# A change to a kernel

A Trainium2 kernel in Tile for eight cores. Each change is traced through the code before it is run; then its result is given, and at the end why.

## The inputs

From the reference program:

~~~python
D_MODEL = 1024
BATCH = 1
SEQ = 1024
DEPTH = 1
DEC_BATCH = 1
DEC_SEQ = 512
PAST_LEN = 128
N_META = 16
N_HEADS = 16
N_KV_HEADS = 4
HEAD_DIM = 64
GQA_GROUP = N_HEADS // N_KV_HEADS
ATTN_WIDTH = N_HEADS * HEAD_DIM
KV_WIDTH = N_KV_HEADS * HEAD_DIM
WINDOW = 128
BLOCK = 128
POOL_WINDOWS = (2, 4, 8, 16)
POOL_GROUPS = len(POOL_WINDOWS)
POOL_GROUP_WIDTH = 128
POOL_WIDTH = POOL_GROUPS * POOL_GROUP_WIDTH
N_BRANCHES = 2
IN_WIDTH = ATTN_WIDTH + 2 * KV_WIDTH + POOL_WIDTH + N_BRANCHES * D_MODEL
D_FF = 4 * D_MODEL
LN_EPS = 1e-5
DEEPNORM_ALPHA = float((2 * DEPTH) ** 0.25)
DEEPNORM_BETA = float((8 * DEPTH) ** -0.25)
kernel_name = "hybrid_swa_pool_deepnorm_encoder"
F32 = jnp.float32
_first_inputs = setup_float32
_narrow_inputs = setup_float32
~~~

The reference program's inputs, by name, type and shape, before any split over the cores:

~~~text
x_prompt: bfloat16 [1, 1024, 1024]
x_sample: bfloat16 [1, 512, 1024]
meta_tokens: bfloat16 [16, 1024]
ln_emb_g: bfloat16 [1024]
ln_emb_b: bfloat16 [1024]
w_in: bfloat16 [1, 1024, 4096]
sink: bfloat16 [1, 16]
w_pool: bfloat16 [1, 4, 128, 128]
pool_scale: bfloat16 [1, 512]
w_bo_attn: bfloat16 [1, 1024, 1024]
w_bo_pool: bfloat16 [1, 512, 1024]
w_out: bfloat16 [1, 1024, 1024]
ln1_g: bfloat16 [1, 1024]
ln1_b: bfloat16 [1, 1024]
w_mlp1: bfloat16 [1, 1024, 4096]
b_mlp1: bfloat16 [1, 4096]
w_mlp2: bfloat16 [1, 4096, 1024]
b_mlp2: bfloat16 [1, 1024]
ln2_g: bfloat16 [1, 1024]
ln2_b: bfloat16 [1, 1024]
~~~

## The kernel

This version passes the check below.

~~~python
import numpy as np
import ml_dtypes
from concourse import mybir
import concourse.bass as bass
from concourse.libnrt import PhysicalAddress, get_dma_mask_from_physical, logical_to_physical_core_id
from concourse.tile import collective_barrier_group_sizes
from concourse.masks import make_identity
BF = mybir.dt.bfloat16
F32 = mybir.dt.float32
ALU = mybir.AluOpType
ACT = mybir.ActivationFunctionType
AX = mybir.AxisListType
NC = 8
ALPHA = float(2.0 ** 0.25)
EPS = 1e-5
GROUPS = [list(range(8))]
BIG = 1e30
def input_shard_spec():
    rows = ("core_a", "core_b", "hbm")
    return {"x_prompt": (None, rows, None), "x_sample": (None, rows, None)}
def _tables():
    rel = np.zeros((NC, 128, 736), np.float32)
    q = np.arange(128)
    for c in range(NC):
        k = np.arange(384) - 128
        d = np.abs(k[None, :] - q[:, None]).astype(np.float32)
        pos = c * 128 + k
        bad = (d > 128) | ((pos < 0) | (pos >= 1024))[None, :]
        rel[c, :, 0:384] = np.where(bad, BIG, d)
        qb = np.arange(64)
        kb = np.arange(-128, 192)
        d = np.abs(kb[None, :] - qb[:, None]).astype(np.float32)
        pos = c * 64 + kb
        bad = (d > 128) | ((pos < 0) | (pos >= 512))[None, :]
        m = np.where(bad, BIG, d)
        rel[c, 0:64, 400:720] = m
        rel[c, 64:128, 400:720] = m
    slope = np.zeros((128, 8), np.float32)
    for qd in range(8):
        slope[0:64, qd] = 2.0 ** (-(2 * qd + 1) / 2.0)
        slope[64:128, qd] = 2.0 ** (-(2 * qd + 2) / 2.0)
    band = np.zeros((NC, 2, 128, 4, 192), np.float32)
    inv = np.zeros((NC, 4, 192), np.float32)
    for c in range(NC):
        for g, w in enumerate((2, 4, 8, 16)):
            for o0, n, own, hl in ((0, 128, (0, 0), 80), (128, 64, (1, 0), 96)):
                for t in range(n):
                    cnt = 0
                    for j in range(t - w // 2, t + w // 2):
                        if j < 0:
                            row = (1, 80 + j) if c == 0 else (1, hl + 8 + j)
                        elif j < n:
                            row = (own[0], j)
                        elif c < 7:
                            row = (1, hl + 8 + j - n)
                        else:
                            continue
                        band[c, row[0], row[1], g, o0 + t] += 1.0
                        cnt += 1
                    band[c, own[0], t, g, o0 + t] -= cnt
                    inv[c, g, o0 + t] = 1.0 / cnt
    band = band.transpose(0, 2, 1, 3, 4).reshape(NC, 128, 2 * 4 * 192)
    return rel.astype(ml_dtypes.bfloat16), slope, band.astype(ml_dtypes.bfloat16), inv.reshape(NC, 768)
def kernel(tc, ins, outs):
    nc = tc.nc
    V, S, G, T = nc.vector, nc.scalar, nc.gpsimd, nc.tensor
    rel_np, slope_np, band_np, inv_np = _tables()
    rel_d = nc.inline_tensor(rel_np, "rel_tab")
    slope_d = nc.inline_tensor(slope_np, "slope_tab")
    band_d = nc.inline_tensor(band_np, "band_tab")
    inv_d = nc.inline_tensor(inv_np, "inv_tab")
    pid = nc.partition_id()
    def after(inst, prev):
        tc.add_manual_dep(inst.ins, prev.ins.name, mybir.DependencyInfo(mybir.DependencyClass.Sync, mybir.DependencyReason.DATA), reason="order")
    def inorder(inst, prev):
        tc.add_manual_dep(inst.ins, prev.ins.name, mybir.DependencyInfo(mybir.DependencyClass.NoSync, mybir.DependencyReason.DATA), reason="order")
    def places(arm):
        root = arm.logical - arm.logical % 8
        phys = [logical_to_physical_core_id(root + i, arm.node_id_4, trn_type="TRN2") for i in range(8)]
        return arm.logical % 8, phys, lambda a, b: get_dma_mask_from_physical(phys[a], phys[b])
    from contextlib import ExitStack
    with ExitStack() as st:
        cst = st.enter_context(tc.sbuf_pool(name="cst", bufs=1))
        wp = st.enter_context(tc.sbuf_pool(name="wp", bufs=1))
        ph = ExitStack()
        p1 = ph.enter_context(tc.sbuf_pool(name="p1", bufs=1))
        wk = ph.enter_context(tc.sbuf_pool(name="wk", bufs=2))
        ps = st.enter_context(tc.psum_pool(name="ps", bufs=1))
        def mm_tile(name="mm"):
            return ps.tile([128, 512], F32, name=name, tag="mm", bufs=3)
        def s_tile(name="sp"):
            return ps.tile([128, 512], F32, name=name, tag="s", bufs=3)
        def t_tile(name="tp"):
            return ps.tile([128, 1024], BF, name=name, tag="pt", bufs=2)
        R = p1.tile([128, 5, 640], BF, name="R")
        KM = p1.tile([128, 2, 16], BF, name="KM")
        VB = p1.tile([128, 3, 256], BF, name="VB")
        HX = p1.tile([128, 2, 2, 8, 8], BF, name="HX")
        PK = p1.tile([128, 2, 2, 8, 8], BF, name="PK")
        VO = p1.tile([128, 256], BF, name="VO")
        left = collective_barrier_group_sizes(8, nc.trn_type)
        tok = p1.tile([128, 1], F32, name="tok")
        G.memset(tok[:], 0.0)
        G.memset(VB[64:128, 2, :], 0.0)
        ones = cst.tile([128, 128], BF, name="ones")
        G.memset(ones[:], 1.0)
        warm = ps.tile([128, 512], F32, name="warm", tag="s", bufs=3)
        for _ in range(66):
            T.matmul(warm[:, 0:128], lhsT=ones[:], rhs=ones[:], start=True, stop=True)
        xch = ExitStack()
        cc = xch.enter_context(tc.collective(replica_groups=GROUPS, shared_outs=[R[:], VB[:], HX[:]], sems=2 + len(left)))
        epsc = cst.tile([128, 3], F32, name="epsc")
        V.memset(epsc[:, 0:1], EPS)
        V.memset(epsc[:, 1:2], EPS / (ALPHA * ALPHA))
        V.memset(epsc[:, 2:3], -0.5)
        scr = cst.tile([128, 2], F32, name="scr")
        S.activation(scr[:, 0:1], epsc[:, 0:1], ACT.Sqrt)
        xa = p1.tile([128, 1024], BF, name="xa")
        xb = p1.tile([128, 1024], BF, name="xb")
        xp, xs, mt = ins["x_prompt"], ins["x_sample"], ins["meta_tokens"]
        vec = cst.tile([68, 128], BF, name="vec")
        vrow = {}
        r0 = 0
        for nm, nr in (("ln_emb_g", 8), ("ln_emb_b", 8), ("ln1_g", 8), ("ln1_b", 8), ("pool_scale", 4), ("b_mlp1", 32)):
            vrow[nm] = (r0, nr)
            r0 += nr
        def ld_vec(eng, nm):
            r, n = vrow[nm]
            src = ins[nm][:] if nm.startswith("ln_emb") else ins[nm][0]
            eng.dma_start(out=vec[r:r + n, :], in_=src.rearrange("(r c) -> r c", c=128))
        win = ins["w_in"][0].rearrange("(k p) c -> p k c", p=128)
        def wbig(i):
            return wp.tile([128, 4096], BF, name=f"wb{i}", tag="wb", bufs=12)
        def ld_in(n, c0):
            t = wbig(n)[:].rearrange("p (k c) -> p k c", k=8)
            return t, nc.sync.dma_start(out=t, in_=win[:, :, c0:c0 + 512])
        wkv = wbig(0)[:].rearrange("p (k c) -> p k c", k=8)
        nc.sync.dma_start(out=xa[:], in_=xp[0, :, :])
        nc.sync.dma_start(out=xb[0:64, :], in_=xs[0, :, :])
        nc.sync.dma_start(out=xb[64:80, :], in_=mt[:, :])
        nc.sync.dma_start(out=wkv[:, :, 0:256], in_=win[:, :, 1024:1280])
        ld_vec(nc.sync, "ln_emb_g")
        ld_vec(nc.sync, "ln_emb_b")
        nc.sync.dma_start(out=wkv[:, :, 256:512], in_=win[:, :, 1280:1536])
        ident = cst.tile([128, 128], BF, name="ident")
        make_identity(nc, ident[:])
        rel = p1.tile([128, 736], BF, name="rel")
        nc.sync.dma_start(out=rel[:], in_=rel_d[bass.ds(pid, 1), :, :].squeeze(0))
        wq0, _ = ld_in(1, 0)
        slp = cst.tile([128, 8], F32, name="slp")
        nc.sync.dma_start(out=slp[:], in_=slope_d[:, :])
        snk16 = cst.tile([128, 16], BF, name="snk16")
        nc.sync.dma_start(out=snk16[:], in_=ins["sink"][0].partition_broadcast(128))
        wq1, _ = ld_in(3, 512)
        wu = wbig(2)[:].rearrange("p (k c) -> p k c", k=8)
        band = p1.tile([128, 2, 4, 192], BF, name="band")
        inv = p1.tile([128, 4, 192], F32, name="inv")
        wpool = wp.tile([128, 4, 128], BF, name="wpool")
        aggr = {}
        def stats(x, n, tag):
            stt = cst.tile([128, 2, 6], F32, name="stt", tag=tag + "st", bufs=2)
            for h in range(2):
                V.bn_stats(stt[:n, h, :], x[:n, h * 512:(h + 1) * 512])
            mv = cst.tile([128, 2], F32, name="mv", tag=tag + "mv", bufs=2)
            aggr[tag, n] = V.bn_aggr(mv[:n], stt[:n])
            return mv
        def rstd(mv, n, eps_col, tag):
            rs = cst.tile([128, 2], F32, name="rs", tag=tag + "rs", bufs=2)
            S.activation(rs[:n, 0:1], mv[:n, 1:2], ACT.Sqrt, bias=epsc[:n, eps_col:eps_col + 1])
            V.reciprocal(rs[:n, 1:2], rs[:n, 0:1])
            return rs
        xT = cst.tile([128, 8, 240], BF, name="xT")
        xh = [wk.tile([128, 1024], BF, name="xh", bufs=2) for _ in range(2)]
        mva = stats(xa, 128, "e")
        rsa = rstd(mva, 128, 0, "e")
        mvb = stats(xb, 80, "e")
        rsb = rstd(mvb, 80, 0, "e")
        inorder(V.tensor_scalar(xh[0][:], xa[:], mva[:, 0:1], rsa[:, 1:2], op0=ALU.subtract, op1=ALU.mult), aggr["e", 80])
        V.tensor_scalar(xh[1][:80], xb[:80], mvb[:80, 0:1], rsb[:80, 1:2], op0=ALU.subtract, op1=ALU.mult)
        vps = t_tile("vps")
        T.transpose(vps[:, 0:16], vec[0:16, :], ident[0:16, 0:16])
        vc = cst.tile([128, 68], F32, name="vc")
        V.tensor_copy(vc[:, 0:16], vps[:, 0:16])
        embg, embb, l1g, l1b, psc, b1c = (vc[:, a:b] for a, b in ((0, 8), (8, 16), (16, 24), (24, 32), (32, 36), (36, 68)))
        for k in range(8):
            tp = t_tile() if k % 2 else ps.tile([128, 1024], BF, name="tps", tag="s", bufs=3)
            T.transpose(tp[:, 0:128], xh[0][:, k * 128:(k + 1) * 128], ident[:])
            T.transpose(tp[:, 128:208], xh[1][:80, k * 128:(k + 1) * 128], ident[:80, :80])
            if k in (1, 3, 5):
                S.activation(xT[:, k, 0:208], tp[:, 0:208], ACT.Identity, bias=embb[:, k:k + 1], scale=embg[:, k:k + 1])
            else:
                V.tensor_scalar(xT[:, k, 0:208], tp[:, 0:208], embg[:, k:k + 1], embb[:, k:k + 1], op0=ALU.mult, op1=ALU.add)
        for n, (c0, dt_) in enumerate(((120, 64), (0, 128))):
            for t in range(2):
                G.tensor_copy(PK[:, n, t, :, :], xT[:, :, c0 + t * dt_:c0 + t * dt_ + 8])
        for p in range(2):
            acc = mm_tile()
            for k in range(8):
                T.matmul(acc[:, 0:208], lhsT=wkv[:, k, p * 128:(p + 1) * 128], rhs=xT[:, k, 0:208], start=(k == 0), stop=(k == 7))
            V.tensor_copy(R[:, 2, p * 128:(p + 1) * 128], acc[:, 0:128])
            S.copy(R[:, 2, 512 + p * 64:512 + (p + 1) * 64], acc[:, 128:192])
            S.copy(KM[:, p, :], acc[:, 192:208])
        acc = mm_tile()
        for k in range(8):
            T.matmul(acc[0:80, 0:256], lhsT=xT[:, k, 128:208], rhs=wkv[:, k, 256:512], start=(k == 0), stop=(k == 7))
        S.copy(VB[0:64, 1, :], acc[0:64, 0:256])
        V.tensor_copy(VO[64:80, :], acc[64:80, 0:256])
        S.copy(VB[64:80, 2, :], acc[64:80, 0:256])
        acc = mm_tile()
        for k in range(8):
            T.matmul(acc[:, 0:256], lhsT=xT[:, k, 0:128], rhs=wkv[:, k, 256:512], start=(k == 0), stop=(k == 7))
        after(nc.sync.dma_start(out=wu, in_=win[:, :, 1536:2048]), V.tensor_copy(R[:, 2, 256:512], acc[:, 0:256]))
        for arm in tc.SwitchCoreId([mybir.EngineType.Pool], n=256):
            me, phys, mask = places(arm)
            got = sum((4 - abs(d)) * bin(mask((me - d) % 8, me)).count("1") for d in (-1, 1, -2, 2))
            sent = sum((4 - abs(d)) * bin(mask(me, (me + d) % 8)).count("1") for d in (-1, 1, -2, 2))
            def send(d, dst, src):
                to = (me + d) % 8
                pa = PhysicalAddress.from_phys(phys[to], node_id=arm.node_id_4)
                cc.remote_dma(dst, src, remote_sem=cc.sems[0], local_sem=cc.sems[1], pid=pa.pnc, routing_id=pa.rid, dma_engine_mask=mask(me, to))
            for d in (1, -1, 2, -2):
                s = 2 - d
                h = 64 * (s % 2)
                send(d, VB[h:h + 64, s // 2, :], VB[0:64, 1, :])
            for d in (2, -2):
                send(d, R[:, 2 - d, 512:640], R[:, 2, 512:640])
            for d in (1, -1):
                send(d, R[:, 2 - d, :], R[:, 2, :])
            for n, d in enumerate((1, -1)):
                send(d, HX[:, n].rearrange("p t k c -> p (t k c)"), PK[:, n].rearrange("p t k c -> p (t k c)"))
            cc.wait_inc(cc.sems[0], got, acquire=[R[:], VB[:], HX[:]])
            cc.wait_inc(cc.sems[1], sent, acquire_for_writing=[R[:], VB[:], PK[:]], block_collective=True)
        units = []
        for p in range(2):
            for isb in (False, True):
                for i in range(2 if isb else 4):
                    for a in range(2):
                        units.append((p, isb, a, i))
        tts = {}
        def gen_bias(n):
            p, isb, a, i = units[n]
            j = 2 * p + a
            t = p1.tile([128, 404], F32, name="tt", tag="tt", bufs=9)
            if isb:
                G.tensor_scalar(t[:, 0:336], rel[:, 400:736], slp[:, 2 * j + i:2 * j + i + 1], 1.0, op0=ALU.mult, op1=ALU.mult)
                c = 16 + 2 * j + i
                G.tensor_copy(t[:, 336:337], nsnk[:, c:c + 1])
            else:
                G.tensor_scalar(t[:, 0:400], rel[:, 0:400], 2.0 ** (-(4 * j + i + 1) / 2.0), 1.0, op0=ALU.mult, op1=ALU.mult)
                c = 4 * j + i
                G.tensor_copy(t[:, 400:401], nsnk[:, c:c + 1])
            tts[n] = t
        qT = p1.tile([128, 8, 192], BF, name="qT")
        ev = 0
        last = {}
        def qtile(p, i):
            w = (wq0, wq1)[p]
            acc = mm_tile()
            for k in range(8):
                for a in range(2):
                    last[p] = T.matmul(acc[a * 64:(a + 1) * 64, 0:192], lhsT=w[:, k, a * 256 + i * 64:a * 256 + (i + 1) * 64], rhs=xT[:, k, 0:192], start=(k == 0), stop=(k == 7))
            if i % 2:
                return S.mul(qT[:, 4 * p + i, :], acc[:, 0:192], -0.125)
            return V.tensor_scalar_mul(qT[:, 4 * p + i, :], acc[:, 0:192], -0.125)
        nsnk = cst.tile([128, 24], F32, name="nsnk")
        V.tensor_scalar_mul(nsnk[:, 0:16], snk16[:], -1.0)
        sv = snk16[:].rearrange("p (q e) -> p e q", e=2)
        for e in range(2):
            V.tensor_scalar_mul(nsnk[e * 64:(e + 1) * 64, 16:24], sv[e * 64:(e + 1) * 64, e, :], -1.0)
        q0 = qtile(0, 0)
        for i in range(1, 4):
            qtile(0, i)
        sel = p1.tile([128, 4, 128], BF, name="sel")
        G.memset(sel[:], 0.0)
        for i in range(4):
            G.tensor_copy(sel[64:80, i, 32 * i:32 * i + 16], ident[64:80, 64:80])
        VM = p1.tile([128, 4, 256], BF, name="VM")
        for i in range(2):
            acc = mm_tile()
            for e in range(2):
                T.matmul(acc[:, e * 256:(e + 1) * 256], lhsT=sel[64:80, 2 * i + e, :], rhs=VO[64:80, :], start=True, stop=True)
            V.tensor_copy(VM[:, 2 * i:2 * i + 2, :], acc[:].rearrange("p (e c) -> p e c", e=2))
        wg = []
        def ld_gate(n):
            t, d = ld_in(4 + n, 2048 + 512 * ((n + 2) % 4))
            if n == 0:
                after(d, q0)
            wg.append(t)
        ld_gate(0)
        ld_gate(1)
        d = nc.sync.dma_start(out=band[:].rearrange("p a g c -> p (a g c)"), in_=band_d[bass.ds(pid, 1), :, :].squeeze(0))
        after(d, q0)
        d = nc.sync.dma_start(out=inv[:].rearrange("p g c -> p (g c)"), in_=inv_d[bass.ds(pid, 1), :].squeeze(0).partition_broadcast(128))
        after(d, q0)
        after(nc.sync.dma_start(out=wpool[:], in_=ins["w_pool"][0].rearrange("g c d -> c g d")), q0)
        vec2 = cst.tile([52, 128], BF, name="vec2")
        r0 = 0
        for nm, nr in (("ln1_g", 8), ("ln1_b", 8), ("pool_scale", 4), ("b_mlp1", 32)):
            after(nc.sync.dma_start(out=vec2[r0:r0 + nr, :], in_=ins[nm][0].rearrange("(r c) -> r c", c=128)), q0)
            r0 += nr
        for n in range(2, 4):
            ld_gate(n)
        wbp = wbig("bp")[:].rearrange("p (k c) -> p k c", k=4)
        nc.sync.dma_start(out=wbp, in_=ins["w_bo_pool"][0].rearrange("(k p) c -> p k c", p=128))
        wba = [wbig(f"ba{p}")[:].rearrange("p (k c) -> p k c", k=4) for p in range(2)]
        wba_src = ins["w_bo_attn"][0].rearrange("(p a i d) c -> a d p i c", p=2, a=2, i=4, d=64)
        for a in range(2):
            for p in range(2):
                nc.sync.dma_start(out=wba[p][a * 64:(a + 1) * 64, :, :], in_=wba_src[a, :, p])
        wo = [wbig(f"o{p}")[:].rearrange("p (k c) -> p k c", k=4) for p in range(2)]
        for p in range(2):
            nc.sync.dma_start(out=wo[p], in_=ins["w_out"][0].rearrange("(k p) c -> p k c", p=128)[:, 4 * p:4 * p + 4, :])
        w1v = ins["w_mlp1"][0].rearrange("(k p) c -> p k c", p=128)
        w1 = []
        bc = []
        for i in range(8):
            t = wbig(f"w1_{i}")[:].rearrange("p (k c) -> p k c", k=8)
            nc.sync.dma_start(out=t, in_=w1v[:, :, i * 512:(i + 1) * 512])
            w1.append(t)
            if i == 0:
                for n, nm in enumerate(("ln1_g", "ln1_b", "ln2_g", "ln2_b", "b_mlp2")):
                    b = cst.tile([128, 1024], BF, name=f"bc{n}")
                    after(nc.sync.dma_start(out=b[:], in_=ins[nm][0].partition_broadcast(128)), q0)
                    bc.append(b)
        w2v = ins["w_mlp2"][0].rearrange("(k p) c -> p k c", p=128)
        w2 = []
        for i in range(8):
            tv = wbig(8 + i)[:].rearrange("p (k c) -> p k c", k=4)
            nc.sync.dma_start(out=tv, in_=w2v[:, 4 * i:4 * i + 4, :])
            w2.append(tv)
        for n in range(9):
            gen_bias(n)
        for i in range(4):
            q1 = qtile(1, i)
        u1 = p1.tile([128, 512], BF, name="u1")
        u2 = p1.tile([128, 512], BF, name="u2")
        dT = p1.tile([128, 4, 192], BF, name="dT")
        yp = p1.tile([128, 4, 192], BF, name="yp")
        def uproj(b):
            ut, o, n = ((u1, 0, 128), (u2, 128, 112))[b]
            if b == 1:
                for side in range(2):
                    for t in range(2):
                        c0 = 208 + 16 * t + 8 * side
                        inorder(S.copy(xT[:, :, c0:c0 + 8], HX[:, side, t, :, :]), q1)
            acc = mm_tile()
            for k in range(8):
                T.matmul(acc[0:n, :], lhsT=xT[:, k, o:o + n], rhs=wu[:, k, :], start=(k == 0), stop=(k == 7))
            S.copy(ut[0:n, :], acc[0:n, :])
        def vcs(_):
            vps2 = t_tile("vps2")
            T.transpose(vps2[:, 0:52], vec2[:, :], ident[0:52, 0:52])
            V.tensor_copy(vc[:, 16:68], vps2[:, 0:52])
        def dwin(g0):
            for g in (g0, g0 + 1):
                acc = mm_tile()
                T.matmul(acc[:, 0:192], lhsT=u1[:, g * 128:(g + 1) * 128], rhs=band[:, 0, g, :], start=True, stop=False)
                T.matmul(acc[:, 0:192], lhsT=u2[0:112, g * 128:(g + 1) * 128], rhs=band[0:112, 1, g, :], start=False, stop=True)
                V.tensor_tensor(dT[:, g, :], acc[:, 0:192], inv[:, g, :], op=ALU.mult)
        def ypool(g0):
            for g in (g0, g0 + 1):
                acc = mm_tile()
                T.matmul(acc[:, 0:192], lhsT=wpool[:, g, :], rhs=dT[:, g, :], start=True, stop=True)
                S.mul(yp[:, g, :], acc[:, 0:192], psc[:, g:g + 1])
        tg = cst.tile([128, 16, 192], BF, name="tg")
        mB = cst.tile([128, 8, 192], BF, name="mB")
        mT = cst.tile([128, 8, 192], BF, name="mT")
        tanhs = []
        def gate(n):
            acc = mm_tile()
            w = wg[((n // 4) + 2) % 4]
            for k in range(8):
                T.matmul(acc[:, 0:192], lhsT=w[:, k, (n % 4) * 128:(n % 4 + 1) * 128], rhs=xT[:, k, 0:192], start=(k == 0), stop=(k == 7))
            tanhs.append(S.activation(tg[:, n, :], acc[:, 0:192], ACT.Tanh, scale=0.5))
        def bpool(f):
            acc = mm_tile()
            for k in range(4):
                T.matmul(acc[:, 0:192], lhsT=wbp[:, k, f * 128:(f + 1) * 128], rhs=yp[:, k, :], start=(k == 0), stop=(k == 3))
            V.scalar_tensor_tensor(mB[:, f, :], tg[:, 8 + f, :], 1.0, acc[:, 0:192], op0=ALU.add, op1=ALU.mult)
        half = {}
        def battn(f, first):
            if first:
                half[f] = s_tile() if f < 3 else mm_tile()
            acc = half[f]
            for k in range(4) if first else range(4, 8):
                T.matmul(acc[:, 0:192], lhsT=wba[k // 4][:, k % 4, f * 128:(f + 1) * 128], rhs=oT[:, k, :], start=(k == 0), stop=(k == 7))
        fillers = [(uproj, 0), (uproj, 1), (gate, 8), (gate, 9), (gate, 10), (gate, 11), (vcs, 0), (gate, 12), (gate, 13), (dwin, 0), (gate, 14), (dwin, 2), (gate, 15), (ypool, 0), (gate, 0), (ypool, 2)]
        for n in range(7):
            fillers += [(gate, n + 1), (bpool, n)]
        fillers += [(bpool, 7)]
        cost = {uproj: 21, gate: 8, vcs: 1, dwin: 4, ypool: 2, bpool: 4}
        end_fill = 3
        total = sum(cost[f] for f, _ in fillers[:-end_fill])
        spent = 0
        def fill(goal):
            nonlocal spent
            while fillers and spent + cost[fillers[0][0]] // 2 <= goal:
                f, arg = fillers.pop(0)
                spent += cost[f]
                f(arg)
        oT = cst.tile([128, 8, 192], BF, name="oT")
        ptb = [p1.tile([128, 2, 404], BF, name=f"ptb{n}") for n in range(2)]
        for t in ptb:
            G.memset(t[:, :, 336:404], 0.0)
        pms = [p1.tile([128, 2, 128], BF, name=f"pms{n}") for n in range(2)]
        for t in pms:
            G.memset(t[:], 0.0)
        nptb = 0
        steps = [units[i:i + 2] for i in range(0, 24, 2)]
        state = {}
        PTs = {}
        def scores(s):
            nonlocal nptb
            p, isb, _, i = steps[s][0]
            L = 336 if isb else 400
            if isb:
                Pt = ptb[nptb % 2]
                nptb += 1
            else:
                Pt = wk.tile([128, 2, 404], BF, name="Pt", bufs=4)
            mn = wk.tile([128, 2], F32, name="mn", bufs=4)
            ls = wk.tile([128, 2], F32, name="ls", bufs=4)
            sps = [s_tile(), s_tile()]
            for h in range(2 if isb else 1):
                for meta in range(2):
                    for a in range(2):
                        r = slice(a * 64, (a + 1) * 64)
                        if isb:
                            rhs = KM[r, p, :] if meta else R[r, :, 512 + p * 64:512 + (p + 1) * 64]
                            o = sps[a][h * 64:(h + 1) * 64, 320:336] if meta else sps[a][h * 64:(h + 1) * 64, 0:320]
                            T.matmul(o, lhsT=qT[r, 4 * p + 2 * i + h, 128:192], rhs=rhs, start=True, stop=True)
                        else:
                            rhs = KM[r, p, :] if meta else R[r, 1:4, p * 128:(p + 1) * 128]
                            o = sps[a][:, 384:400] if meta else sps[a][:, 0:384]
                            m = T.matmul(o, lhsT=qT[r, 4 * p + i, 0:128], rhs=rhs, start=True, stop=True)
                            if s == 0:
                                inorder(m, last[1])
            for a in range(2):
                n = 2 * s + a
                c = 16 + 2 * (2 * p + a) + i if isb else 4 * (2 * p + a) + i
                t = tts[n]
                V.tensor_tensor_reduce(out=t[:, 0:L], in0=sps[a][:, 0:L], in1=t[:, 0:L], scale=1.0, scalar=nsnk[:, c:c + 1], op0=ALU.add, op1=ALU.min, accum_out=mn[:, a:a + 1])
                S.activation(Pt[:, a, 0:L + 1], t[:, 0:L + 1], ACT.Exp, bias=mn[:, a:a + 1], scale=-1.0, accum_out=ls[:, a:a + 1])
                if n + 9 < 24:
                    gen_bias(n + 9)
            state[s] = (Pt, ls)
        def norm(s):
            p, isb, _, i = steps[s][0]
            Pt, ls = state[s]
            rl = wk.tile([128, 2], F32, name="rl", bufs=4)
            V.reciprocal(rl[:], ls[:])
            for a in range(2):
                L = 336 if isb else 384
                E = G if a else V
                E.tensor_scalar(Pt[:, a, 0:L], Pt[:, a, 0:L], rl[:, a:a + 1], 1.0, op0=ALU.mult, op1=ALU.mult)
                if not isb:
                    E.tensor_scalar(pms[p][:, a, 32 * i:32 * i + 16], Pt[:, a, 384:400], rl[:, a:a + 1], 1.0, op0=ALU.mult, op1=ALU.mult)
        def trans(s):
            p, isb, _, i = steps[s][0]
            Pt, ls = state[s]
            key = (p, isb)
            if key not in PTs:
                PTs[key] = (wk.tile([128, 3, 2, 256], BF, name="PTb", bufs=1) if isb else wk.tile([128, 3, 2, 512], BF, name="PT", bufs=2), None if isb else wk.tile([128, 2, 128], BF, name="PTm", bufs=2))
            PT, PTm = PTs[key]
            tp = t_tile("tpp")
            for a in range(2):
                for c in range(3):
                    T.transpose(tp[:, c * 256 + a * 128:c * 256 + (a + 1) * 128], Pt[:, a, c * 128:(c + 1) * 128], ident[:])
                if not isb and i == 3:
                    T.transpose(tp[:, 768 + a * 128:768 + (a + 1) * 128], pms[p][:, a, :], ident[:])
            src = tp[:, 0:768].rearrange("p (c a q) -> p c a q", c=3, a=2)
            dst = PT[:, :, :, i * 128:(i + 1) * 128]
            if s % 3 == 2:
                S.copy(dst, src)
            else:
                V.tensor_copy(dst, src)
            if not isb and i == 3:
                S.copy(PTm[:], tp[:, 768:1024].rearrange("p (a q) -> p a q", a=2))
        def pv(p, isb):
            ob = mm_tile("ob")
            w = 256 if isb else 512
            PT, PTm = PTs[(p, isb)]
            for c in range(3):
                for a in range(2):
                    j = 2 * p + a
                    T.matmul(ob[a * 64:(a + 1) * 64, 0:w], lhsT=VB[:, c, j * 64:(j + 1) * 64] if isb else R[:, 1 + c, 256 + j * 64:256 + (j + 1) * 64], rhs=PT[:, c, a, :], start=(c == 0), stop=(isb and c == 2))
            if not isb:
                for i in range(4):
                    for a in range(2):
                        j = 2 * p + a
                        T.matmul(ob[a * 64:(a + 1) * 64, i * 128:(i + 1) * 128], lhsT=VM[:, i, j * 64:(j + 1) * 64], rhs=PTm[:, a, :], start=False, stop=(i == 3))
            if isb:
                V.tensor_copy(oT[:, 4 * p:4 * p + 4, 128:192], ob[:, 0:256].rearrange("p (i q) -> p i q", i=4))
            else:
                V.tensor_copy(oT[:, 4 * p:4 * p + 4, 0:128], ob[:, 0:512].rearrange("p (i q) -> p i q", i=4))
        last_step = {}
        for s, (u0, u1_) in enumerate(steps):
            last_step[s] = (u0[0], u0[1]) if s == len(steps) - 1 or steps[s + 1][0][:2] != u0[:2] else None
        for s in range(len(steps) + 3):
            if s < len(steps):
                scores(s)
            if 0 <= s - 1 < len(steps):
                norm(s - 1)
            if 0 <= s - 2 < len(steps):
                trans(s - 2)
            if s < 13:
                fill(total * (s + 1) // 13)
            else:
                fill(spent + (6 if s == 13 else 12))
            if s == 14:
                for f in range(4):
                    battn(f, True)
            if 0 <= s - 3 and last_step[s - 3]:
                pv(*last_step[s - 3])
        fill(9999)
        signalled = 0
        for n, size in enumerate(left):
            if n:
                cc.wait_inc(cc.sems[1 + n], signalled, acquire=[tok[:]])
            sig = cc.remote_sem_update_broadcast(cc.sems[2 + n], replica_group_size=size, release=[tok[:]]).ins
            signalled = sig.remote_sem_inc()
        cc.wait_inc(cc.sems[1 + len(left)], signalled, acquire=[tok[:]])
        xch.close()
        for f in range(8):
            if f >= 4:
                battn(f, True)
            battn(f, False)
            acc = half[f]
            t = wk.tile([128, 192], BF, name="t1")
            V.scalar_tensor_tensor(t[:], tg[:, f, :], 1.0, acc[:, 0:192], op0=ALU.add, op1=ALU.mult)
            V.tensor_tensor(mT[:, f, :], t[:], mB[:, f, :], op=ALU.add)
        after(S.activation(scr[:, 1:2], epsc[:, 0:1], ACT.Sqrt), tanhs[-1])
        ph.close()
        p2 = st.enter_context(tc.sbuf_pool(name="p2", bufs=1, reuse_waits="tile"))
        wk2 = st.enter_context(tc.sbuf_pool(name="wk2", bufs=3, reuse_waits="tile"))
        yT = p2.tile([128, 8, 192], BF, name="yT")
        yg = p2.tile([128, 8, 194], BF, name="yg")
        sq = p2.tile([128, 8, 192], BF, name="sq")
        V.tensor_copy(yg[:, :, 192:193], l1g.unsqueeze(2))
        V.tensor_copy(yg[:, :, 193:194], l1b.unsqueeze(2))
        smp = ps.tile([128, 512], F32, name="smp", tag="s", bufs=3)
        sqp = ps.tile([128, 512], F32, name="sqp", tag="s", bufs=3)
        def stat(k):
            T.matmul(smp[:, 0:192], lhsT=ones[:], rhs=yT[:, k, :], start=(k == 0), stop=(k == 7))
            T.matmul(sqp[:, 0:192], lhsT=ones[:], rhs=sq[:, k, :], start=(k == 0), stop=(k == 7))
        for f in range(8):
            acc = mm_tile()
            for k in range(8):
                T.matmul(acc[:, 0:192], lhsT=wo[k // 4][:, k % 4, f * 128:(f + 1) * 128], rhs=mT[:, k, :], start=(k == 0), stop=(k == 7))
            V.scalar_tensor_tensor(yT[:, f, :], acc[:, 0:192], 0.5 / ALPHA, xT[:, f, 0:192], op0=ALU.mult, op1=ALU.add)
            S.activation(sq[:, f, :], yT[:, f, :], ACT.Square)
            V.tensor_scalar(yg[:, f, 0:192], yT[:, f, :], l1g[:, f:f + 1], None, op0=ALU.mult)
            if f >= 2:
                stat(f - 2)
        mu = p2.tile([128, 192], F32, name="mu")
        nrsf = p2.tile([128, 192], F32, name="nrsf")
        hT = p2.tile([128, 32, 192], BF, name="hT")
        def up_mm(f):
            m = f % 6
            acc = mm_tile() if m < 3 else ps.tile([128, 512], F32, name="mo", tag="s", bufs=3) if m == 3 else ps.tile([128, 512], F32, name="mp", tag="pt", bufs=2)
            for k in range(8):
                T.matmul(acc[:, 0:194], lhsT=w1[f // 4][:, k, (f % 4) * 128:(f % 4 + 1) * 128], rhs=yg[:, k, :], start=(k == 0), stop=(k == 7))
            return acc
        def up_ev(f, acc):
            cz = wk2.tile([128, 2], F32, name="cz")
            V.tensor_copy(cz[:], acc[:, 192:194])
            V.tensor_tensor(cz[:, 1:2], cz[:, 1:2], b1c[:, f:f + 1], op=ALU.add)
            t = wk2.tile([128, 192], F32, name="tz")
            V.scalar_tensor_tensor(t[:], mu[:], cz[:, 0:1], acc[:, 0:192], op0=ALU.mult, op1=ALU.subtract)
            t2 = wk2.tile([128, 192], F32, name="tz2")
            G.tensor_tensor(t2[:], t[:], nrsf[:], op=ALU.mult)
            t3 = wk2.tile([128, 192], BF, name="tz3")
            S.activation(t3[:], t2[:], ACT.Relu, bias=cz[:, 1:2])
            S.activation(hT[:, f, :], t3[:], ACT.Square)
        accs = [up_mm(0)]
        stat(6)
        stat(7)
        mu2 = p2.tile([128, 192], F32, name="mu2")
        var = p2.tile([128, 192], F32, name="var")
        sd1 = p2.tile([128, 192], F32, name="sd1")
        V.tensor_scalar_mul(mu[:], smp[:, 0:192], 1.0 / 1024)
        V.tensor_tensor(mu2[:], mu[:], mu[:], op=ALU.mult)
        V.scalar_tensor_tensor(var[:], sqp[:, 0:192], 1.0 / 1024, mu2[:], op0=ALU.mult, op1=ALU.subtract)
        V.tensor_scalar(var[:], var[:], 0.0, None, op0=ALU.max)
        S.activation(sd1[:], var[:], ACT.Sqrt, bias=epsc[:, 1:2])
        V.tensor_scalar_mul(sd1[:], sd1[:], -1.0)
        V.reciprocal(nrsf[:], sd1[:])
        for f in range(1, 32):
            accs.append(up_mm(f))
            up_ev(f - 1, accs[f - 1])
        up_ev(31, accs[31])
        pieces = ((0, 2), (64, 2), (128, 4), (160, 4))
        mt = p2.tile([128, 2, 6, 32], F32, name="mt")
        for n, t in enumerate((mu, nrsf)):
            V.transpose(mt[:, n, :, :].rearrange("p b t -> p (b t)"), t[:])
        mrow = p2.tile([128, 2, 2], F32, name="mrow")
        for q in range(4):
            r = slice(q * 32, (q + 1) * 32)
            V.tensor_copy(mrow[r, :, :], mt[r, :, q % 2:4:2, 0])
        def rowstat(c, n):
            return mrow[:, n, c:c + 1] if c < 2 else mt[:, n, 2 + c, 0:1]
        accs2 = [mm_tile("m2a"), ps.tile([128, 512], F32, name="m2b", tag="s", bufs=3), mm_tile("m2c"), mm_tile("m2d")]
        def down(c, k0, k1, prev):
            t0, ng = pieces[c]
            n, w = 128 // ng, 1024 // ng
            for k in range(k0, k1):
                for g in range(ng):
                    m = T.matmul(accs2[c][g * n:(g + 1) * n, 0:w], lhsT=hT[:, k, t0:t0 + n], rhs=w2[k // 4][:, k % 4, g * w:(g + 1) * w], start=(k == 0), stop=(k == 31))
                    if prev is not None and k == k0:
                        inorder(m, prev)
            return m
        last0 = down(0, 0, 16, None)
        tps = []
        for ng in (2, 4):
            tp = t_tile(f"ty{ng}")
            tps.append(tp)
            for c in range(4):
                if pieces[c][1] != ng:
                    continue
                t0 = pieces[c][0]
                n, w = 128 // ng, 1024 // ng
                for k in range(8):
                    g, kk = divmod(k, 8 // ng)
                    c0 = (c % 2) * w + kk * 128
                    m = T.transpose(tp[g * n:(g + 1) * n, c0:c0 + 128], yT[:, k, t0:t0 + n], ident[:])
                    inorder(m, last0)
        last0 = down(0, 16, 32, down(1, 0, 16, m))
        bA = p2.tile([128, 1024], BF, name="bA")
        V.scalar_tensor_tensor(bA[:], bc[1][:], ALPHA, bc[4][:], op0=ALU.mult, op1=ALU.add)
        tabs = {}
        for ng in (2, 4):
            n, w = 128 // ng, 1024 // ng
            avg = p2.tile([128, ng, n], F32, name=f"avg{ng}")
            tab = [p2.tile([128, w], BF, name=f"tab{ng}_{x}") for x in range(4)]
            for g in range(ng):
                r = slice(g * n, (g + 1) * n)
                V.tensor_scalar_mul(avg[r, :, :], ident[r, r].unsqueeze(1).broadcast_to([n, ng, n]), 1.0 / ng)
                for t, src in zip(tab, (bc[0], bA, bc[2], bc[3])):
                    S.copy(t[r, :], src[r, g * w:(g + 1) * w])
            tabs[ng] = (avg, tab)
        res = []
        for c in range(4):
            ng = pieces[c][1]
            w = 1024 // ng
            tab = tabs[ng][1]
            t = p2.tile([128, w], F32, name=f"res{c}")
            V.tensor_scalar(t[:], tps[c // 2][:, (c % 2) * w:(c % 2 + 1) * w], rowstat(c, 0), rowstat(c, 1), op0=ALU.subtract, op1=ALU.mult)
            V.scalar_tensor_tensor(t[:], t[:], -ALPHA, tab[0][:], op0=ALU.mult, op1=ALU.mult)
            G.tensor_tensor(t[:], t[:], tab[1][:], op=ALU.add)
            res.append(t)
        yrow = [p2.tile([128, 1024 // ng], F32, name=f"yrow{c}") for c, (_, ng) in enumerate(pieces)]
        ev = [p2.tile([128, 8, 1024 // ng], BF, name=f"ev{c}") for c, (_, ng) in enumerate(pieces)]
        with tc.collective(replica_groups=GROUPS, shared_outs=[t[:] for t in ev], sems=4) as cc:
            def gather(c):
                for arm in tc.SwitchCoreId([mybir.EngineType.Pool], n=256):
                    me, phys, mask = places(arm)
                    if me == 0:
                        if c == 0:
                            cc.wait_entry_barrier(synchronizes=[t[:] for t in ev])
                        cc.wait_inc(cc.sems[c], sum(bin(mask(i, 0)).count("1") for i in range(1, 8)), acquire=[ev[c][:]])
                    else:
                        pa = PhysicalAddress.from_phys(phys[0], node_id=arm.node_id_4)
                        cc.remote_dma(ev[c][:, me, :], ev[c][:, 0, :], remote_sem=cc.sems[c], pid=pa.pnc, routing_id=pa.rid, dma_engine_mask=mask(me, 0))
            def means(c):
                y, ng = yrow[c], pieces[c][1]
                V.tensor_tensor(y[:], accs2[c][:, 0:1024 // ng], res[c][:], op=ALU.add)
                st2 = wk2.tile([128, 6], F32, name="st2")
                V.bn_stats(st2[:], y[:])
                mv = wk2.tile([128, 2], F32, name="mv2")
                V.bn_aggr(mv[:], st2[:].unsqueeze(1))
                V.scalar_tensor_tensor(mv[:, 1:2], mv[:, 0:1], mv[:, 0:1], mv[:, 1:2], op0=ALU.mult, op1=ALU.add)
                stp = s_tile("stp")
                return stp, T.matmul(stp[:, 0:2], lhsT=tabs[ng][0][:].rearrange("p g t -> p (g t)"), rhs=mv[:], start=True, stop=True)
            def finish(c, stp):
                y, (t0, ng) = yrow[c], pieces[c]
                n, w = 128 // ng, 1024 // ng
                tab = tabs[ng][1]
                ms = wk2.tile([128, 8], F32, name="ms")
                V.tensor_copy(ms[:, 0:2], stp[:, 0:2])
                V.tensor_tensor(ms[:, 2:3], ms[:, 0:1], ms[:, 0:1], op=ALU.mult)
                d = V.tensor_scalar(ms[:, 3:4], ms[:, 1:2], ms[:, 2:3], 0.0, op0=ALU.subtract, op1=ALU.max)
                S.activation(ms[:, 4:5], ms[:, 3:4], ACT.Sqrt, bias=epsc[:, 0:1])
                inorder(V.scalar_tensor_tensor(y[:], y[:], ms[:, 0:1], tab[2][:], op0=ALU.subtract, op1=ALU.mult), d)
                V.reciprocal(ms[:, 5:6], ms[:, 4:5])
                V.scalar_tensor_tensor(ev[c][:, 0, :], y[:], ms[:, 5:6], tab[3][:], op0=ALU.mult, op1=ALU.add)
                gather(c)
                with tc.If(pid == 0):
                    for g in range(ng):
                        eng = S if c == 3 and g % 2 else nc.sync
                        eng.dma_start(out=outs[c // 2][0, :, g * w:(g + 1) * w].rearrange("(r v p) c -> v p r c", v=2, p=n)[c % 2], in_=ev[c][g * n:(g + 1) * n])
            prev = down(1, 16, 26, last0)
            for c in range(4):
                stp, m = means(c)
                if c < 3:
                    prev = down(c + 1, 26 if c == 0 else 20, 32, m)
                if c < 2:
                    prev = down(c + 2, 0, 20, prev)
                finish(c, stp)
~~~

## The check

Each version is built for the chip and then run in the instruction-level simulator with its race detector on. The run must end, and the outputs must be finite and agree with the reference within bounds. A version can fail by a data race, a semaphore race, a deadlock, NaN or inf, wrong values, a read of memory that it has not written, or a refusal by the build. The simulator fills memory that was never written with NaN and refuses most reads of bytes that still belong to an earlier tile. Tile gives a tile its slot at its first write; tiles of one tag take their slots in the order in which the code first writes them, while other ready work may be reordered; a deadlock over slots is found when the kernel is built. The race detector takes semaphore waits and drains, with what follows from them, as order. Queue order serves between TensorE's matmuls and transposes, except in the row-tile case below; on another engine it does not order a compute instruction's write after an earlier compute instruction's read, whatever the distance. It also counts as data races, when nothing orders them, two engines on one PSUM bank and 32-partition quadrant, reads included; two matmuls from different row tiles of one tiling mode into one bank and quadrant; and two Pool instructions in which different Q7 cores both read or both write the same 16 partitions, the cores being counted from each operand's start partition. A wait on an engine's compute instruction covers its earlier compute instructions. Most reads of SBUF or PSUM bytes last written under another tensor's name are refused, padding included.

## Change 1, to the kernel above

~~~diff
--- before.py
+++ after.py
@@ -276,7 +276,7 @@
             G.tensor_copy(sel[64:80, i, 32 * i:32 * i + 16], ident[64:80, 64:80])
         VM = p1.tile([128, 4, 256], BF, name="VM")
         for i in range(2):
-            acc = mm_tile()
+            acc = s_tile()
             for e in range(2):
                 T.matmul(acc[:, e * 256:(e + 1) * 256], lhsT=sel[64:80, 2 * i + e, :], rhs=VO[64:80, :], start=True, stop=True)
             V.tensor_copy(VM[:, 2 * i:2 * i + 2, :], acc[:].rearrange("p (e c) -> p e c", e=2))
@@ -354,8 +354,8 @@
         def dwin(g0):
             for g in (g0, g0 + 1):
                 acc = mm_tile()
-                T.matmul(acc[:, 0:192], lhsT=u1[:, g * 128:(g + 1) * 128], rhs=band[:, 0, g, :], start=True, stop=False)
-                T.matmul(acc[:, 0:192], lhsT=u2[0:112, g * 128:(g + 1) * 128], rhs=band[0:112, 1, g, :], start=False, stop=True)
+                T.matmul(acc[:, 0:192], lhsT=u2[0:112, g * 128:(g + 1) * 128], rhs=band[0:112, 1, g, :], start=True, stop=False)
+                T.matmul(acc[:, 0:128], lhsT=u1[:, g * 128:(g + 1) * 128], rhs=band[:, 0, g, 0:128], start=False, stop=True)
                 V.tensor_tensor(dT[:, g, :], acc[:, 0:192], inv[:, g, :], op=ALU.mult)
         def ypool(g0):
             for g in (g0, g0 + 1):
@@ -535,23 +535,30 @@
         wk2 = st.enter_context(tc.sbuf_pool(name="wk2", bufs=3, reuse_waits="tile"))
         yT = p2.tile([128, 8, 192], BF, name="yT")
         yg = p2.tile([128, 8, 194], BF, name="yg")
-        sq = p2.tile([128, 8, 192], BF, name="sq")
+        run = p2.tile([128, 2, 192], F32, name="run")
+        quads = p2.tile([128, 2, 2, 192], BF, name="quads")
         V.tensor_copy(yg[:, :, 192:193], l1g.unsqueeze(2))
         V.tensor_copy(yg[:, :, 193:194], l1b.unsqueeze(2))
         smp = ps.tile([128, 512], F32, name="smp", tag="s", bufs=3)
         sqp = ps.tile([128, 512], F32, name="sqp", tag="s", bufs=3)
-        def stat(k):
-            T.matmul(smp[:, 0:192], lhsT=ones[:], rhs=yT[:, k, :], start=(k == 0), stop=(k == 7))
-            T.matmul(sqp[:, 0:192], lhsT=ones[:], rhs=sq[:, k, :], start=(k == 0), stop=(k == 7))
+        def stat(h):
+            for n, t in enumerate((smp, sqp)):
+                T.matmul(t[:, 0:192], lhsT=ones[:], rhs=quads[:, h, n, :], start=(h == 0), stop=(h == 1))
+        first = {}
         for f in range(8):
             acc = mm_tile()
             for k in range(8):
                 T.matmul(acc[:, 0:192], lhsT=wo[k // 4][:, k % 4, f * 128:(f + 1) * 128], rhs=mT[:, k, :], start=(k == 0), stop=(k == 7))
             V.scalar_tensor_tensor(yT[:, f, :], acc[:, 0:192], 0.5 / ALPHA, xT[:, f, 0:192], op0=ALU.mult, op1=ALU.add)
-            S.activation(sq[:, f, :], yT[:, f, :], ACT.Square)
+            sq = wk2.tile([128, 192], F32, name="sq")
+            S.activation(sq[:], yT[:, f, :], ACT.Square)
             V.tensor_scalar(yg[:, f, 0:192], yT[:, f, :], l1g[:, f:f + 1], None, op0=ALU.mult)
-            if f >= 2:
-                stat(f - 2)
+            h, r = divmod(f, 4)
+            for n, t in enumerate((yT[:, f, :], sq[:])):
+                if r == 0:
+                    first[n] = t
+                else:
+                    G.tensor_tensor(quads[:, h, n, :] if r == 3 else run[:, n, :], first[n] if r == 1 else run[:, n, :], t, op=ALU.add)
         mu = p2.tile([128, 192], F32, name="mu")
         nrsf = p2.tile([128, 192], F32, name="nrsf")
         hT = p2.tile([128, 32, 192], BF, name="hT")
@@ -573,8 +580,9 @@
             S.activation(t3[:], t2[:], ACT.Relu, bias=cz[:, 1:2])
             S.activation(hT[:, f, :], t3[:], ACT.Square)
         accs = [up_mm(0)]
-        stat(6)
-        stat(7)
+        stat(0)
+        accs.append(up_mm(1))
+        stat(1)
         mu2 = p2.tile([128, 192], F32, name="mu2")
         var = p2.tile([128, 192], F32, name="var")
         sd1 = p2.tile([128, 192], F32, name="sd1")
@@ -586,7 +594,8 @@
         V.tensor_scalar_mul(sd1[:], sd1[:], -1.0)
         V.reciprocal(nrsf[:], sd1[:])
         for f in range(1, 32):
-            accs.append(up_mm(f))
+            if f > 1:
+                accs.append(up_mm(f))
             up_ev(f - 1, accs[f - 1])
         up_ev(31, accs[31])
         pieces = ((0, 2), (64, 2), (128, 4), (160, 4))
~~~

### Trace

1. The diff, in order.
 - VM block: `acc = mm_tile()` becomes `s_tile()`, so PSUM tag "mm" gives up two tiles and tag "s" (3 banks) gains two.
 - `dwin`: the u2 matmul goes first over columns 0:192 with start. The u1 matmul goes second over 0:128 only, with stop.
 - Pool p2: `sq` [128,8,192] goes; `run` (F32) and `quads` (BF) come. Tag "sq" in wk2 has 3 buffers.
 - `stat(h)`: two calls replace eight. Each runs two matmuls over `quads`, into smp and sqp.
 - f loop: sums of four are formed on Pool by `G.tensor_tensor`.
 - Tail: `stat(0)`, then `up_mm(1)`, then `stat(1)`; `if f > 1` guards the append.

2. VM on tag "s". Order of first writes: warm, tps for k=0,2,4,6, two VM tiles, then the score tiles. The slots run 0; 1,2,0,1; 2,0; then scores(0) takes 1 and 2. Could a slot cycle form? VM tile 0 takes slot 2, whose earlier owner is tps k=2, read by V. VM tile 1 takes slot 0, freed by the read of tps k=4. Neither read depends on VM. VM's inputs are `sel` (Pool) and `VO` (V), both produced before any score. No cycle.

3. Do the VM matmuls collide across row tiles? They read partitions 64:80, a row tile at 64, while the previous owner's transposes used full rows. The owners are separated by the release through the V read. Inside one tile both e values use the same row tile. The second start clears bits of the bank, not data, as the Trainium skill's PSUM page says; the halves 0:256 and 256:512 are disjoint and neither accumulates. The next owner waits for `V.tensor_copy(VM...)`. Closed.

4. `dwin`: does dropping columns 128:192 of band index 0 lose terms? In `_tables`, the block `(128, 64, (1, 0), 96)` has own[0]=1. For j<0 the row is (1, ...), for j<n it is (1, j), and beyond that (1, hl+8+j-n), or none on core 7. The subtraction uses own[0]=1 as well. Hence band[:,0,:,:,128:192] is zero for every core, and the omitted product is zero.

5. Accumulation in that bank: the first matmul has start=True, writes 0:192 and sets bits on those columns over all four quadrants, since M is 128. The second, with start=False, adds on 0:128, where bits are set. Columns 128:192 hold the u2 product alone. The matmul with stop does not write them; on hardware, the skill's PSUM page says, last_mm has no observable effect. u2 rows 0:112 are written by `S.copy(ut[0:n, :], acc[0:n, :])` with n=112, and both uproj fillers precede (dwin,0). Row counts 112 and 128 both use the full row tile. Values hold.

6. Pool sums by hand. f=0: h=0, r=0, first = {yT[0], sq0}. f=1: run[0]=yT0+yT1 and run[1]=sq0+sq1. f=2: run += t. f=3: quads[:,0,n]=run+t. f=4: first is replaced; f=5 and f=6 refill run; f=7 writes quads[:,1,n]. Each block sums four and all eight are counted. Every run half is written over 192 columns before its first read, and quads likewise; no unwritten byte is read.

7. Operand legality: all operands are in SBUF, so Pool touches no PSUM. Dtypes mix bf16 and F32 inputs, with F32 or bf16 output; `G.tensor_tensor(t[:], t[:], tab[1][:])` already mixes them. All start at partition 0 with 128 partitions, so each Q7 core keeps its own 16. bf16 output of a two-input add is no accumulating reduction.

8. Tag "sq" slots: f=0,1,2 take 0,1,2. f=3 needs sq0 released; its readers are the r=1 adds at f=1, issued earlier. f=4 needs sq1, also read at f=1. f=7 needs sq4, whose last read is at f=5. sq4 as `first` lives two trips, under the three slots. No stale pointer and no deadlock.

9. `run` on Pool: f=3 reads run[0], f=5 writes it, a write after read on one engine, which queue order does not cover for the detector. These are tracked tiles with no untracked view; Tile records RAW, WAR and WAW per access and generates the semaphores, so f=5's write carries a wait on f=3's read. The in-place f=2 add reads and writes the same elements in one instruction. No manual dependency weakens this: no `inorder` was added here.

10. smp and sqp now get their first write at `stat(0)`, after `up_mm(0)` on tag "mm". Tag "s" order: battn halves 0..2, smp, sqp, then "mo" at f=3. smp waits on the V reads of the halves, which are in the mT loop. "mo" at f=9 and f=15 needs V's reads of smp and sqp, issued before the f loop. Separate banks, h=0 start and h=1 adding onto set bits: the other matmuls between them are in other banks.

11. Tail cycle check: stat(1) waits for Pool's f=7 adds, which wait on V and S, which need the wo matmuls and, for `sq`, the slots of step 8. `up_mm(1)` needs a "mm" slot freed by the V read of the acc at f=6. nothing needs stat(1) there. up_ev(0) needs nrsf, which needs stat(1), already issued. "mm" slots: up_mm(0), (1), (2); f=6 needs up_ev(0), issued at f=1. accs: [0,1], f=1 appends nothing and uses accs[0]; f=2 appends accs[2] and uses accs[1]; f=31 leaves 32 entries. Indices agree.

12. Pool blocking: its queue holds the closing `cc.wait_inc` steps before the sums. Those need remote signals that each core sends without needing its own stats. No cycle.

13. Space, bytes per partition, each tile rounded to 32. wp: 98304+1024=99328. cst: 31232 (bc 10240, tg 6144, mB, mT and oT 9216, xT 3840, the rest 1792). p2: yT 3072, yg 3104, run+quads 3072 (exactly what sq held), mu and nrsf 1536, hT 12288, mu2/var/sd1 2304, mt 1536, mrow 32, bA 2048, avg 1024, tables 6144, res 6144, yrow 6144, ev 24576: 73024. wk2: 6144 before, plus sq 3*768=2304, gives 8448. Sum 212032 against 208 KiB = 212992. It fits by 960 bytes, if the builder holds nothing unseen in SBUF.

14. Precision: squares are now F32 and rounded once per sum of four in bf16; 256 such values enter each statistic, so rounding averages out. Previously each square was rounded to bf16. The scale 1/1024 still matches 8*128 elements.

15. Weighing: no fault was found. The riskiest new access is Pool's rewrite of `run` at f=5, closed by Tile's tracked WAR dependency. The remaining doubt is the 960-byte SBUF margin. The forecast is that the version will pass.

Verdict before the run: it passes the check (chance of passing: 82 in 100).

### Result

The version passed the check.

## Why change 1 passed

A near version was refused by the build:

~~~text
ValueError: Not enough space for pool "wk2" with 8.25 kb per partition, max_allocated=0 in MemoryType.SB. There was 7.53125 kb per partition left
Pool allocated at kernel.py:613
~~~

From that version to this one:

~~~diff
--- before.py
+++ after.py
@@ -536,5 +536,5 @@
         yT = p2.tile([128, 8, 192], BF, name="yT")
         yg = p2.tile([128, 8, 194], BF, name="yg")
-        run = [p2.tile([128, 2, 192], F32, name=f"run{n}") for n in range(2)]
+        run = p2.tile([128, 2, 192], F32, name="run")
         quads = p2.tile([128, 2, 2, 192], BF, name="quads")
         V.tensor_copy(yg[:, :, 192:193], l1g.unsqueeze(2))
@@ -559,5 +559,5 @@
                     first[n] = t
                 else:
-                    G.tensor_tensor(quads[:, h, n, :] if r == 3 else run[h][:, n, :], first[n] if r == 1 else run[h][:, n, :], t, op=ALU.add)
+                    G.tensor_tensor(quads[:, h, n, :] if r == 3 else run[:, n, :], first[n] if r == 1 else run[:, n, :], t, op=ALU.add)
         mu = p2.tile([128, 192], F32, name="mu")
         nrsf = p2.tile([128, 192], F32, name="nrsf")
~~~

The tightest place is SBUF space. Pool "wk2" needs 8.25 kb per partition: 6 kb for its older tags plus three buffers of `sq`, 3 × 768 B = 2.25 kb.

The near version held `run` as a list of two [128, 2, 192] F32 tiles, one per `h`. Its message gives 7.53125 kb left, 0.71875 kb (736 B) too little. The line `run = p2.tile([128, 2, 192], F32, name="run")` drops one tile, 2 × 192 × 4 = 1536 B. That leaves 9.03125 kb, so "wk2" fits with 0.78125 kb (800 B) to spare. The deciding rule, that a pool must fit in what remains, comes from the message.

The price is reuse: the Pool add at f=5 rewrites `run`, which the add at f=3 reads. Both use the tile itself, and the language rule that Tile tracks write-after-read on tiles puts the order in; the clean detector run agrees. The sums themselves are right: four feature blocks per `quads[:, h, n, :]`, two calls of `stat`, eight blocks in all.

On a chip. No chip run of this version is shown, and a pass in the simulator leaves that open.

The trace in hindsight. The forecast was right. Step 13 decided it: its sums recount to 99328, 31232, 73024 and 8448 B. Its "It fits by 960 bytes", hedged there, should be 800: the message plus 1536 B leaves 9248 B, not 9408, so 160 B are held by something outside the printed tile sums.

Step 12 is false: "its queue holds the closing `cc.wait_inc` steps". Without `block_collective=True` these execute nothing and hold no engine; later accesses of `tok` wait.

Step 9 closed the rewrite of `run` by Tile's tracking, and step 14's precision estimate held within the check's bounds; the pass settles both doubts for the simulator.

To carry over. When a change adds scratch tiles and rotating buffers late in a kernel with nearly full SBUF, add all live pools in bytes, and treat a sum within a few hundred bytes of the limit as open; if one tile is reused to save space, check that its rewrite is a tracked access.
